# A change to a kernel

A Trainium2 kernel in raw Bass for eight cores. Each change is traced through the code before it is run; then its result is given, and at the end why.

## The inputs

From the reference program:

~~~python
D_MODEL = 2048
BATCH = 4
SEQ = 4096
DEPTH = 1
N_DIFF_HEADS = 6
HEAD_DIM = 128
V_HEAD_DIM = 2 * HEAD_DIM
ATTN_QK_WIDTH = N_DIFF_HEADS * 2 * HEAD_DIM
ATTN_V_WIDTH = N_DIFF_HEADS * V_HEAD_DIM
LAYER_INDEX = 1
LAMBDA_INIT = 0.8 - 0.6 * math.exp(-0.3 * (LAYER_INDEX - 1))
Q_BLOCK = 128
ROPE_THETA = 500000.0
ROT_DIM = HEAD_DIM // 4
N_FOURIER_GROUPS = 4
FOURIER_GROUP_DIM = 128
FOURIER_WIDTH = N_FOURIER_GROUPS * FOURIER_GROUP_DIM
Q_END = ATTN_QK_WIDTH
K_END = Q_END + ATTN_QK_WIDTH
V_END = K_END + ATTN_V_WIDTH
F_END = V_END + FOURIER_WIDTH
GA_END = F_END + D_MODEL
GF_END = GA_END + D_MODEL
IN_WIDTH = GF_END
D_FF = ((8 * D_MODEL // 3 + 255) // 256) * 256
RMS_EPS = 1e-5
kernel_name = "gated_diffattn_fnet_hybrid_block"
def setup_inputs(seed: int = 0) -> dict:
    key = jax.random.key(seed)
    ks = jax.random.split(key, 16)
    f32 = jnp.float32
    def dense(k, fan_in, fan_out):
        return jax.random.normal(k, (fan_in, fan_out), f32) * fan_in ** -0.5
    return {
        "x": jax.random.normal(ks[0], (BATCH, SEQ, D_MODEL), f32),
        "g_mix": 1.0 + 0.02 * jax.random.normal(ks[1], (D_MODEL,), f32),
        "w_in": dense(ks[2], D_MODEL, IN_WIDTH),
        "lambda_q1": 0.1 * jax.random.normal(ks[3], (HEAD_DIM,), f32),
        "lambda_k1": 0.1 * jax.random.normal(ks[4], (HEAD_DIM,), f32),
        "lambda_q2": 0.1 * jax.random.normal(ks[5], (HEAD_DIM,), f32),
        "lambda_k2": 0.1 * jax.random.normal(ks[6], (HEAD_DIM,), f32),
        "g_subln": 1.0 + 0.02 * jax.random.normal(ks[7], (V_HEAD_DIM,), f32),
        "w_attn_branch": dense(ks[8], ATTN_V_WIDTH, D_MODEL),
        "w_four_branch": dense(ks[9], FOURIER_WIDTH, D_MODEL),
        "w_out": dense(ks[10], D_MODEL, D_MODEL),
        "g_ffn": 1.0 + 0.02 * jax.random.normal(ks[11], (D_MODEL,), f32),
        "w_gate": dense(ks[12], D_MODEL, D_FF),
        "w_up": dense(ks[13], D_MODEL, D_FF),
        "w_down": dense(ks[14], D_FF, D_MODEL),
        "g_final": 1.0 + 0.02 * jax.random.normal(ks[15], (D_MODEL,), f32),
    }
~~~

## The kernel

This version passes the check below. Parts that the changes do not touch are left out, as marked.

~~~python
import contextlib
import math
import numpy as np
import ml_dtypes
import concourse.bass as bass
import concourse.mybir as mybir
from concourse.bass_utils import run_bass_kernel_spmd
F32 = mybir.dt.float32
BF16 = mybir.dt.bfloat16
AF = mybir.ActivationFunctionType
ALU = mybir.AluOpType
AX = mybir.AxisListType
# ... lines 13 to 24 left out
K1 = 1024
# ... lines 26 to 40 left out
    def when(self, *key):
        if self.final:
            return self.sem, self.counts[(self.name, key)]
        return self.sem, 1
# ... lines 45 to 48 left out
class Gate:
# ... lines 50 to 52 left out
    def wait_ge(self, sem, value):
        if self.met.get(sem.name, 0) < value:
            self.met[sem.name] = value
            self.eng.wait_ge(sem, value)
# ... lines 57 to 60 left out
        self.at = lo
# ... lines 62 to 69 left out
def projection_plan():
# ... lines 71 to 73 left out
    def alone(P, ms):
        order.append(('f', P, None))
# ... lines 76 to 89 left out
    order.append(('f', 2, None))
# ... lines 91 to 100 left out
    for x in range(24):
        first.append((0, 17 + x))
        if x < 16:
            first.append((1, x))
    for (lo, hi), steps in ((w1, [(1, s) for s in range(16, 41)]),
# ... lines 106 to 109 left out
        for x, step in enumerate(steps):
            at_slot.setdefault(slots[x * len(slots) // len(steps)], []).append(step)
# ... lines 112 to 117 left out
    def bank(key):
        uses.append(key)
        return len(uses) - 1
    loaded = False
    for i, (kd, P, m) in enumerate(order):
        e = {'kind': kd, 'P': P, 'm': m, 'i': i, 'pre': first if i == 0 else []}
        e['slots'] = [at_slot.get((i, s), []) for s in range(8)]
        if kd == 'f':
            e['w'] = list(range(len(loads), len(loads) + 4))
# ... lines 127 to 131 left out
        elif kd == 'v':
            e['w'] = list(range(len(loads), len(loads) + 4))
# ... lines 134 to 139 left out
            e['out'] = list(range(nout, nout + 4))
# ... lines 141 to 167 left out
        entries.append(e)
# ... lines 169 to 191 left out
def projection_stage(g):
# ... lines 193 to 195 left out
    x_at = {key: n for n, key in enumerate(xs)}
# ... lines 197 to 247 left out
        key = uses[use]
        if key[0] in 'fv':
# ... lines 250 to 274 left out
    def pe(e, w):
        held = []
        def form(steps):
            new = [x for x in steps if x[1] < 16]
            now = held + new[:-1]
            held[:] = new[-1:]
            for P, s in now:
# ... lines 282 to 288 left out
        def prod(u, n, b, first):
# ... lines 290 to 295 left out
            elif n == 4:
# ... lines 297 to 308 left out
        for u in entries:
            P, i = u['P'], u['i']
            form(u['pre'])
            if u['kind'] == 'f':
# ... lines 313 to 326 left out
                continue
            if u['kind'] == 'v':
# ... lines 329 to 348 left out
                continue
# ... lines 350 to 363 left out
    def act(e, w):
        def form(steps):
            for P, s in steps:
                if s == 16:
# ... lines 368 to 370 left out
                    elif P > 0:
# ... lines 372 to 379 left out
                if s >= 16:
                    continue
# ... lines 382 to 384 left out
                else:
                    n = x_at[(P, 's', s)]
# ... lines 387 to 390 left out
                elif P > 0:
                    w.wait_ge(*sq_sum.when(SUMMED_BEFORE[P], s + 14))
                e.activation(out=sqb[s % 2][:], in_=src, func=AF.Square, scale=1.0).then_inc(*squared.mark(P, s))
        def store(u):
            P, i = u['P'], u['i']
            for a in range(2):
# ... lines 397 to 399 left out
                elif u['rope']:
# ... lines 401 to 419 left out
        for u in entries:
            P, i = u['P'], u['i']
            form(u['pre'])
            if u['kind'] == 'f':
# ... lines 424 to 434 left out
                continue
            if u['kind'] == 'v':
# ... lines 437 to 450 left out
                continue
# ... lines 452 to 483 left out
    def dve(e, w):
        def form(steps):
            for P, s in steps:
# ... lines 487 to 490 left out
                if s < 17:
                    continue
                k, part = (s - 17) // 3, (s - 17) % 3
                if P > 0:
                    na, nb = x_at[(P, 'f', k)], x_at[(P, 'f', k + 8)]
# ... lines 496 to 498 left out
                if part == 0:
# ... lines 500 to 510 left out
                    elif P > 0:
# ... lines 512 to 518 left out
                elif part == 1:
# ... lines 520 to 578 left out
        for u in entries:
            P, i = u['P'], u['i']
            form(u['pre'])
            if u['kind'] == 'f':
                form(u['slots'][3])
                continue
            if u['kind'] == 'v':
# ... lines 586 to 591 left out
                continue
# ... lines 593 to 640 left out
    def pool(e, w):
        issued = [0]
        def issue(k):
            for _ in range(k):
# ... lines 645 to 649 left out
                if n >= 6:
# ... lines 651 to 653 left out
                    elif k0 == 'v':
# ... lines 655 to 661 left out
                elif kind == 'v':
# ... lines 663 to 666 left out
    def sp(e, w):
# ... lines 668 to 680 left out
        def form(steps):
            for P, s in steps:
                if s < 16:
                    if P > 0:
                        x_issue(x_at[(P, 's', s)] + 4)
                elif s == 16 and P == 3:
                    w.wait_ge(*r_inv.when(3))
                    e.dma_start(out=g.r_scr, in_=acc[0][0:1, :]).then_inc(*r_out.mark())
                elif s >= 17 and (s - 17) % 3 == 0:
                    if P == 3 and s == 17:
                        w.wait_ge(*formed.when(2, 7, 'b'))
                        w.wait_ge(*r_out.end())
                        e.dma_start(out=acc[0][:], in_=bass.AP(g.r_scr.tensor, 0, [[0, 128], [1, 1024]])).then_inc(*r_in.mark())
                    if P > 0:
                        x_issue(x_at[(P, 'f', (s - 17) // 3)] + 4)
        e.dma_start(out=gm[:], in_=g.g_mix).then_inc(*cst_in.mark(0))
        e.dma_start(out=sg[:], in_=g.sgn).then_inc(*cst_in.mark(1))
        for k in range(16):
            e.dma_start(out=x0[k], in_=g.xT[k, 0]).then_inc(*x0_in[k].mark(k))
        x_issue(4)
        tables_before = None
        for u in entries:
            P, i = u['P'], u['i']
            form(u['pre'])
            if u['kind'] == 'f':
                form(u['slots'][3])
                continue
            if u['kind'] == 'v':
                for t in range(8):
                    form(u['slots'][t])
                if P == 3 and u['m'] == 0:
                    for n in f_outs:
                        w.wait_ge(*stored[n % 4].when(n))
                    w.wait_ge(*formed.end())
                    w.wait_ge(*sq_sum.end())
                    w.wait_ge(*last_product(2))
                    g.attention_preload(e, w)
                continue
            if u['tables']:
                if tables_before is not None:
                    w.wait_ge(*summed.when(tables_before, 'r7'))
                else:
                    w.wait_ge(*formed.when(0, 7, 'b'))
                e.dma_start(out=rpb[:, 0, :], in_=g.rope_c[:, P * 1024:(P + 1) * 1024]).then_inc(*tab_in.mark('c', P, i))
                e.dma_start(out=rpb[:, 1, :], in_=g.rope_s[:, P * 1024:(P + 1) * 1024]).then_inc(*tab_in.mark(P, i))
            if u['rope']:
                tables_before = i
            for s in u['slots']:
                form(s)
    return pe, act, dve, pool, sp
def head_rows(i):
    r = [(2 * (i // 4), (i % 4) * 16, 0, 16), (2 * (i // 4), 64 + (i % 4) * 16, 16, 16)]
    a = i * 96
    got = 0
    while got < 96:
        z, o = (a + got) // 128, (a + got) % 128
        n = min(128 - o, 96 - got)
        r.append((2 * z + 1 if z < 3 else 6 + z - 3, o, 32 + got, n))
        got += n
    return r
def mixing_plan():
    start = {}
    for tb in range(3):
        begin = 32 * (6 * tb + 7) + 29
        for u in range(32):
            t = begin + 6 * u
            if t >= 764:
                t = 768 + 5 * (u - (764 - begin + 5) // 6)
            if t < 796:
                start[tb * 32 + u] = t
    fill = {}
    for n, t in start.items():
        if n % 32 < 16:
            for d, part in ((0, ('a', 0, 6)), (1, ('a', 6, 12)), (3, ('f', 12, 16))):
                fill.setdefault(t + d, []).append((n,) + part)
        else:
            for d, part in ((0, ('o', 0, 6)), (1, ('o', 6, 12)), (2, ('o', 12, 16))):
                fill.setdefault(t + d, []).append((n,) + part)
# ... lines 759 to 765 stand in the diff
            ready = 4 * min(8, (g - 9) // 3 + 1)
            due = 32 if last else max(0, 4 * ((g - 13) // 3 + 1))
            here = []
            while i < 32 and (i < due or (i < ready and load + 2 <= 7)):
                here.append(i)
# ... lines 771 to 799 stand in the diff
    X = [at(f"x{i}", (136 + 4 * i) * K1, [128, 4, 512], BF16) for i in range(2)]
    cdf = at("cdf", 144 * K1, [128, 4, 128], F32)
    cdb = at("cd", 146 * K1, [128, 4, 128], BF16)
# ... lines 803 to 810 stand in the diff
    on = [at(f"on{i}", (64 + 2 * i) * K1, [128, 2, 512], BF16) for i in range(9)]
    yb = at("y", 82 * K1, [128, 4, 512], BF16)
    mT = at("m", 86 * K1, [128, 16, 512], BF16)
    wf = [at(f"w{i}", (102 + 4 * i) * K1, [128, 16, 128], BF16) for i in range(3)]
    gates = [at(f"g{i}", (114 + 2 * i) * K1, [128, 2, 512], BF16) for i in range(2)]
    M1 = at("ma", 118 * K1, [128, 512], F32)
    M2 = at("mb", 120 * K1, [128, 512], F32)
    xr = [at(f"xr{i}", (122 + 2 * i) * K1, [128, 512], F32) for i in range(3)]
    q2b = at("q2", 128 * K1, [128, 512], F32)
    gA = [at(f"ga{i}", (130 + 4 * i) * K1, [128, 4, 512], BF16) for i in range(2)]
    ln = [at(f"ln{i}", (138 + 2 * i) * K1, [128, 512], F32) for i in range(2)]
    rho = at("rho", 142 * K1, [128, 512], BF16)
    oo = at("oo", 144 * K1, [128, 2, 512], F32)
    sq = at("sq", 148 * K1, [128, 2, 512], BF16)
    rstd = at("rstd", 150 * K1, [128, 512], F32)
    rr = at("rr", 196 * K1, [128, 512], F32)
    ones = at("ones", 198 * K1, [128, 128], BF16)
    epsb = at("eps", 198 * K1 + 256, [128, 1], F32)
    lam_s = at("lams", 198 * K1 + 288, [128, 8], F32)
    gsb = at("gs", 198 * K1 + 320, [128, 2], F32)
    gss = at("gss", 198 * K1 + 352, [128, 2], F32)
    g_ffn_s = g.g_ffn_s = at("gffn", CST, [128, 16], F32)
    g_fin_s = g.g_fin_s = at("gfin", CST + 64, [128, 16], F32)
    ones_f = g.ones_f = at("onesf", CST + 256, [128, 128], F32)
    Rb = g.Rb = at("R", CST + 1024, [128, 4, 512], F32)
    eps_s = g.eps_s = epsb
    psc = [g.ps[:, 2 * i:2 * i + 2, :] for i in range(2)]
    pacc = pb[4:6]
    psm = pb[6]
    pab = pb[0:4]
    py = pb[4:6]
    k_in = [dsig(f"k_in{i}") for i in range(6)]
    v_in = [dsig(f"v_in{i}") for i in range(6)]
    q_in = [dsig(f"q_in{i}") for i in range(2)]
    lam_ld = dsig("lam_ld")
    f_in = dsig("f_in")
    cd_in = dsig("cd_in")
    t_in = [[dsig(f"t_in{i}{v}") for v in range(2)] for i in range(2)]
    y_out = dsig("y_out")
    y_in = dsig("y_in")
    conv = dsig("conv")
    wr = g.wr = [nc.alloc_sbuf_tensor_at(f"e_w{i}", [128, 16, 128], BF16, offset=BASE + 152 * K1 + i * 4 * K1) for i in range(6)]
    w_in = g.w_in = [dsig(f"e_w_in{i}") for i in range(6)]
    wf_in = [dsig(f"wf_in{i}") for i in range(3)]
    gate_in = [dsig(f"gate_in{i}") for i in range(2)]
    xr_in = [dsig(f"xr_in{i}") for i in range(3)]
    x2_out = [dsig(f"x2_out{i}") for i in range(3)]
    cst_in = dsig("e_cst_in")
    lam_dve = sig("lam_dve")
    lam_exp = sig("lam_exp")
    scored = sig("scored")
    exped = sig("exped")
    combed = sig("combed")
    valued = sig("valued")
    group = sig("group")
    ones_mm = sig("ones_mm")
    lned = sig("lned")
    ratio = sig("ratio")
    ratio_exp = sig("ratio_exp")
    inv = sig("inv")
    scaled = sig("scaled")
    sqd = sig("sqd")
    ss_mm = sig("ss_mm")
    root = sig("root")
    normed = sig("normed")
    cd_cast = sig("cd_cast")
    pos = sig("pos")
    half = sig("half")
    folded = sig("folded")
    chan = sig("chan")
# ... lines 881 to 889 left out
    g.cst_in, g.valued, g.scored, g.x2_out, g.product_mix = cst_in, valued, scored, x2_out, product
# ... lines 891 to 896 left out
    for t in sorted(fill):
        for (n, kind, k0, k1) in fill[t]:
            if k0 == 0 or kind == 'f':
                seq7.append((n, kind))
    n_mid = len(start)
    g.tail_w = list(range(n_mid, 128))
    tail_keys = [('o', n) for n in range(n_mid, 96)] + [('f', 96), ('f', 97), ('f', 98)]
    for dc in range(16):
        tail_keys.append(('a', 96 + dc))
        if dc < 13:
            tail_keys.append(('f', 99 + dc))
        if dc == 1:
            tail_keys += [('R', 0), ('R', 1)]
    for dc in range(16):
        tail_keys.append(('o', 112 + dc))
        if dc == 3:
            tail_keys.append(('R', 2))
# ... lines 914 to 920 left out
        kind, dc = key
# ... lines 922 to 946 left out
    def pe(e, w):
# ... lines 948 to 970 left out
        def score(s, x):
# ... lines 972 to 977 left out
            elif s > 0:
# ... lines 979 to 983 left out
        def ones_product(s, t):
            w.wait_ge(*group.when(s, t))
            if t == 4 and s >= 2:
                w.wait_ge(*root.when('ln', s - 2))
            elif t == 4:
                w.wait_ge(*lned.when(s, 0))
            elif t == 0 and s > 0:
# ... lines 991 to 1006 left out
        def value(s, i):
            j = i // 4
            piece = 8 * s + j
            w.wait_ge(*combed.when(s, j))
# ... lines 1011 to 1013 left out
            elif i == 0:
                w.wait_ge(*scaled.when(s - 1))
            for d in range(2):
                ins = e.matmul(pacc[d][:], lhsT=vh[piece % 6][:, i % 4, d * 128:(d + 1) * 128], rhs=pg[place[s][j]][:, i % 4, :], start=i == 0, stop=i == 31, skip_group_check=True)
            if i % 4 == 3:
                ins.then_inc(*valued.mark(s, j))
# ... lines 1020 to 1054 left out
        for p in range(25):
            for x in range(32):
# ... lines 1057 to 1067 left out
                for (n, kind, k0, k1) in fill.get(t, []):
# ... lines 1069 to 1074 left out
                    elif kind == 'f':
# ... lines 1076 to 1078 left out
                for s, i in vals.get(t, []):
                    value(s, i)
        for key in tail_keys:
            kind, n = key
            if kind == 'R':
                inv_rms(n)
                continue
# ... lines 1086 to 1091 left out
            elif kind == 'a':
# ... lines 1093 to 1095 left out
    def act(e, w):
# ... lines 1097 to 1107 left out
            for im in range(2):
                w.wait_ge(*chan.when(u, im))
                e.copy(out=y_all[:, 2 * rb + im, q, :], in_=py[im][:]).then_inc(*ycopy.mark(u, im))
        def exponent(s, x):
            n = x // 2
            w.wait_ge(*scored.when(s, x))
            if x % 2 == 0:
                if s == 0 and n == 12:
                    w.wait_ge(*y_out.end())
                rel = before[s][n]
                if rel is not None and rel[0] == 'combed':
                    w.wait_ge(*combed.when(rel[1], rel[2]))
                elif rel is not None:
                    w.wait_ge(*valued.when(rel[1], rel[2]))
            c2 = x % 2 * 2
            e.activation(out=pg[place[s][n]][:, c2:c2 + 2, :], in_=psc[x % 2][:, :, :], func=AF.Exp, scale=scale).then_inc(*exped.mark(s, x))
        def log_sum(s, c):
            w.wait_ge(*ones_mm.when(s, 4 * c + 3))
            if s > 0:
                w.wait_ge(*ratio.when(s - 1, 'rho'))
            e.activation(out=ln[c][:], in_=psm[:], func=AF.Ln, scale=1.0).then_inc(*lned.mark(s, c))
        def ratio_of(s):
            w.wait_ge(*ratio.when(s, 'd'))
            e.activation(out=ln[1][:], in_=ln[1][:], func=AF.Exp, scale=1.0).then_inc(*ratio_exp.mark(s))
        def inverse(s):
            if s > 0:
                w.wait_ge(*scaled.when(s - 1))
            w.wait_ge(*lned.when(s, 0))
            e.activation(out=rr[:], in_=ln[0][:], func=AF.Exp, scale=-1.0).then_inc(*inv.mark(s))
        def rms(s):
            w.wait_ge(*ss_mm.when(s))
            w.wait_ge(*lam_dve.when('eps'))
            if s > 0:
                w.wait_ge(*normed.when(s - 1))
            e.activation(out=rstd[:], in_=psm[:], func=AF.Ln, scale=1.0 / 256.0, bias=epsb[:, 0:1]).then_inc(*root.mark('ln', s))
            w.wait_ge(*root.when('ln', s))
            e.activation(out=rstd[:], in_=rstd[:], func=AF.Exp, scale=-0.5).then_inc(*root.mark('exp', s))
        def square(n):
            tb, _, dc = unit_kind(n)
            m = tb * 16 + dc
            w.wait_ge(*resid.when(n))
            if dc == 0:
                e.activation(out=Rb[:, tb, :], in_=xr[m % 3][:], func=AF.Square, scale=1.0).then_inc(*sq_done.mark(tb, 0, dc))
            else:
                if dc > 1:
                    w.wait_ge(*ssq.when(tb, 0, dc - 1))
                elif tb > 0:
                    w.wait_ge(*ssq.when(tb - 1, 0, 15))
                e.activation(out=q2b[:], in_=xr[m % 3][:], func=AF.Square, scale=1.0).then_inc(*sq_done.mark(tb, 0, dc))
        def inv_rms(tb):
            w.wait_ge(*rs_mm.when(tb, 0))
            e.activation(out=Rb[:, tb, :], in_=pb[tail_bank[('R', tb)]][:], func=AF.Ln, scale=1.0 / D, bias=eps_s[:, 0:1]).then_inc(*rs_act.mark('ln', tb, 0))
            w.wait_ge(*rs_act.when('ln', tb, 0))
            e.activation(out=Rb[:, tb, :], in_=Rb[:, tb, :], func=AF.Exp, scale=-0.5).then_inc(*rs_act.mark('exp', tb, 0))
        for u in range(8):
            halves(u)
            if u > 0:
                outputs(u - 1)
        outputs(7)
        w.wait_ge(*folded.end())
        squares = {start[n] + 4: n for n in start if n % 32 >= 16}
        for p in range(25):
            for x in range(32):
                t = 32 * p + x
                if p < 24:
                    exponent(p, x)
                if p == 0 and x == 16:
                    w.wait_ge(*lam_dve.when('sums'))
                    e.activation(out=lam_s[:, 2:4], in_=lam_s[:, 0:2], func=AF.Exp, scale=1.0).then_inc(*lam_exp.mark())
                if x == 3 and p > 0:
# ... lines 1178 to 1184 stand in the diff
                if x == 24 and p >= 2:
                    rms(p - 2)
                if t in squares:
                    square(squares[t])
        for key in tail_keys:
            kind, n = key
            if key == ('a', 96):
                rms(23)
            if kind == 'R':
                inv_rms(n)
            elif kind == 'o':
                square(n)
    def dve(e, w):
        for s in g.stage_a_done + g.stage_a_stored:
            w.wait_ge(*s.end())
        def fold(u):
            for v in range(2):
                n = u * 4 + v * 2
                w.wait_ge(*pos.when(u, v, 0))
                w.wait_ge(*half.when(u, v))
                if u >= 2:
                    w.wait_ge(*chan.when(u - 2, 1))
                e.tensor_tensor(out=X[u % 2][:, v, :], in0=pab[n % 4][:], in1=a2[u % 2][:, v, :], op=ALU.add)
                e.tensor_tensor(out=X[u % 2][:, 2 + v, :], in0=pab[n % 4][:], in1=a2[u % 2][:, v, :], op=ALU.subtract).then_inc(*folded.mark(u, v))
        def tree(s, t):
            lo, hi = pg[place[s][2 * t]], pg[place[s][2 * t + 1]]
            w.wait_ge(*exped.when(s, 4 * t + 3))
            old = 8 * s + t - 2
            if old >= 0:
                w.wait_ge(*ones_mm.when(old // 8, old % 8))
            if not summed_once(s, t):
                e.tensor_tensor(out=gA[t % 2][:], in0=lo[:], in1=hi[:], op=ALU.add).then_inc(*group.mark(s, t))
                return
            e.tensor_tensor(out=gA[t % 2][:], in0=lo[:], in1=hi[:], op=ALU.add).then_inc(*group.mark(s, t, 'half'))
            w.wait_ge(*group.when(s, t, 'half'))
            e.tensor_tensor(out=gA[t % 2][:, 0:2, :], in0=gA[t % 2][:, 0:2, :], in1=gA[t % 2][:, 2:4, :], op=ALU.add).then_inc(*group.mark(s, t))
        def ratio_log(s):
            w.wait_ge(*lned.when(s, 1))
            e.tensor_tensor(out=ln[1][:], in0=ln[0][:], in1=ln[1][:], op=ALU.subtract).then_inc(*ratio.mark(s, 'd'))
        def ratio_scale(s):
            w.wait_ge(*ratio_exp.when(s))
            w.wait_ge(*lam_dve.when('lam'))
            e.tensor_scalar(out=rho[:], in0=ln[1][:], scalar1=lam_s[:, 5:6], scalar2=None, op0=ALU.mult).then_inc(*ratio.mark(s, 'rho'))
        def combine_maps(s, j):
            one, two = pg[place[s][j]], pg[place[s][8 + j]]
            w.wait_ge(*ratio.when(s, 'rho'))
            e.tensor_tensor(out=two[:], in0=two[:], in1=rho[:].unsqueeze(1).broadcast_to([128, 4, 512]), op=ALU.mult).then_inc(*combed.mark(s, j, 'scaled'))
            w.wait_ge(*combed.when(s, j, 'scaled'))
            e.tensor_tensor(out=one[:], in0=one[:], in1=two[:], op=ALU.add).then_inc(*combed.mark(s, j))
        def rescale(s):
            w.wait_ge(*inv.when(s))
            w.wait_ge(*valued.when(s, 7))
            if s > 0:
                w.wait_ge(*sqd.when(s - 1))
                w.wait_ge(*normed.when(s - 1))
            for j in range(2):
                ins = e.tensor_tensor(out=oo[:, j, :], in0=pacc[j][:], in1=rr[:], op=ALU.mult)
            ins.then_inc(*scaled.mark(s))
        def normalise(s):
            tb, h = s // 6, s % 6
            w.wait_ge(*root.when('exp', s))
            w.wait_ge(*scaled.when(s))
            if s >= 9:
                w.wait_ge(*product.when('a', (s - 9) // 6 * 32 + 15))
            for j in range(2):
                ins = e.scalar_tensor_tensor(out=on[s % 9][:, j, :], in0=oo[:, j, :], scalar=gss[:, j:j + 1], in1=rstd[:], op0=ALU.mult, op1=ALU.mult)
            ins.then_inc(*normed.mark(s))
        def gate_attn(n, bank):
            tb, _, dc = unit_kind(n)
            c = tb * 16 + dc
            w.wait_ge(*gate_in[c % 2].when(c))
            w.wait_ge(*product.when('a', n))
            if c > 0:
                w.wait_ge(*merged.when('m', n - 1 if dc else n - 17))
            e.tensor_tensor(out=M1[:], in0=bank[:], in1=gates[c % 2][:, 0, :], op=ALU.mult).then_inc(*merged.mark('a', n))
        def gate_four(n, bank):
            tb, _, dc = unit_kind(n)
            c = tb * 16 + dc
            w.wait_ge(*gate_in[c % 2].when(c))
            w.wait_ge(*product.when('f', n))
            e.tensor_tensor(out=M2[:], in0=bank[:], in1=gates[c % 2][:, 1, :], op=ALU.mult).then_inc(*merged.mark('f', n))
            w.wait_ge(*merged.when('f', n))
# ... lines 1267 to 1272 stand in the diff
            m = tb * 16 + dc
            w.wait_ge(*product.when('o', n))
            w.wait_ge(*xr_in[m % 3].when(m))
            e.tensor_tensor(out=xr[m % 3][:], in0=bank[:], in1=xr[m % 3][:], op=ALU.add).then_inc(*resid.mark(n))
        def square_sum(n):
            tb, _, dc = unit_kind(n)
            if dc == 0:
                return
            w.wait_ge(*sq_done.when(tb, 0, dc))
            if dc > 1:
                w.wait_ge(*ssq.when(tb, 0, dc - 1))
            e.tensor_tensor(out=Rb[:, tb, :], in0=Rb[:, tb, :], in1=q2b[:], op=ALU.add).then_inc(*ssq.mark(tb, 0, dc))
        e.memset(ones[:], 1.0).then_inc(*lam_dve.mark('ones'))
        e.memset(epsb[:], EPS).then_inc(*lam_dve.mark('eps'))
        e.memset(ones_f[:], 1.0).then_inc(*cst_set.mark(0))
        w.wait_ge(*cd_in.end())
        e.tensor_copy(out=cdb[:], in_=cdf[:]).then_inc(*cd_cast.mark())
        for u in range(8):
            fold(u)
        w.wait_ge(*lam_ld.end())
        e.tensor_tensor(out=lam_w[:, 0, :], in0=lam_in[:, 0, :], in1=lam_in[:, 1, :], op=ALU.mult).then_inc(*lam_dve.mark('m0'))
        e.tensor_tensor(out=lam_w[:, 1, :], in0=lam_in[:, 2, :], in1=lam_in[:, 3, :], op=ALU.mult).then_inc(*lam_dve.mark('m1'))
        w.wait_ge(*lam_dve.when('m1'))
        e.reduce_sum(out=lam_s[:, 0:1], in_=lam_w[:, 0, :], axis=AX.X).then_inc(*lam_dve.mark('s0'))
        e.reduce_sum(out=lam_s[:, 1:2], in_=lam_w[:, 1, :], axis=AX.X).then_inc(*lam_dve.mark('sums'))
        e.tensor_scalar(out=gss[:], in0=gsb[:], scalar1=1.0 - LAMBDA_INIT, scalar2=None, op0=ALU.mult).then_inc(*lam_dve.mark('gss'))
        w.wait_ge(*lam_dve.when('gss'))
        w.wait_ge(*chan.end())
        w.wait_ge(*cst_in.end())
        first, second, outs, sums = {}, {}, {}, {}
        for n, t in start.items():
            if n % 32 < 16:
                first[t + 2], second[t + 4] = n, n
            else:
                outs[t + 3], sums[t + 5] = n, n
        for p in range(25):
            for x in range(32):
                t = 32 * p + x
                if t in sums:
                    square_sum(sums[t])
                if t in first:
                    gate_attn(first[t], pb[7])
                if t in second:
                    gate_four(second[t], pb[7])
                if t in outs:
                    residual(outs[t], pb[7])
                if p == 0 and x == 20:
                    w.wait_ge(*lam_exp.when())
                    e.tensor_tensor(out=lam_s[:, 4:5], in0=lam_s[:, 3:4], in1=lam_s[:, 2:3], op=ALU.subtract).then_inc(*lam_dve.mark('d'))
                    w.wait_ge(*lam_dve.when('d'))
# ... lines 1323 to 1329 stand in the diff
                if x == 4 and p > 0:
                    ratio_scale(p - 1)
                if x >= 4 and x % 3 == 1 and x <= 25 and p > 0:
                    combine_maps(p - 1, (x - 4) // 3)
                if x >= 5 and x % 4 == 1 and p < 24:
                    tree(p, x // 4 - 1)
                if x == 27 and p >= 2:
                    normalise(p - 2)
        for n in range(n_mid, 96):
            residual(n, pb[tail_bank[('o', n)]])
            square_sum(n)
        rescale(23)
        normalise(23)
        for dc in range(16):
            gate_attn(96 + dc, pb[tail_bank[('a', 96 + dc)]])
            gate_four(96 + dc, pb[tail_bank[('f', 96 + dc)]])
            if dc in (5, 8, 11, 14):
                g.h_form(e, w, 0, dc // 3 - 1)
        for dc in range(16):
            residual(112 + dc, pb[tail_bank[('o', 112 + dc)]])
            square_sum(112 + dc)
            if dc in (2, 5, 8, 11):
                g.h_form(e, w, 0, 4 + dc // 3)
    def load_tail(e, w, i):
        if i >= 6:
            old = n_mid + i - 6
            if old % 32 < 16:
                w.wait_ge(*product.when('f', old))
            w.wait_ge(*product.when('o' if old % 32 >= 16 else 'a', old))
        e.dma_start(out=wr[i % 6][:], in_=g.w_scr[(n_mid + i) % 32]).then_inc(*w_in[i % 6].mark(i))
    g.load_tail = load_tail
    def tail_read(n):
        return product.when('o' if n % 32 >= 16 else 'a', n)
    g.tail_read = tail_read
    def pool(e, w):
        def squares(s):
            w.wait_ge(*scaled.when(s))
            if s > 0:
                w.wait_ge(*ss_mm.when(s - 1))
            for j in range(2):
                ins = e.tensor_tensor(out=sq[:, j, :], in0=oo[:, j, :], in1=oo[:, j, :], op=ALU.mult)
            ins.then_inc(*sqd.mark(s))
        for p in range(26):
            if p < 7:
                w.wait_ge(*scored.when(p, 0))
                for i in range(max(0, 5 * p - 3), 5 * p + 2):
                    e.dma_start(out=g.w_scr[i], in_=g.w_af[i] if i < 16 else g.w_o[i - 16]).then_inc(*conv.mark(i))
            if p == 24:
                w.wait_ge(*scored.end())
                for i in range(4):
                    load_tail(e, w, i)
            if p >= 2:
                squares(p - 2)
            if p == 24:
                w.wait_ge(*valued.end())
                load_tail(e, w, 4)
                load_tail(e, w, 5)
    def load_table(e, rb, v):
        src = g.dft_c if v == 0 else g.dft_s
        for k0 in range(0, 16, 8):
            e.dma_start(out=tab[rb][v][:, k0:k0 + 8, :], in_=src[k0 * 128:k0 * 128 + 1024, rb * 512:(rb + 1) * 512].rearrange("(k p) n -> p k n", p=128)).then_inc(*t_in[rb][v].mark(k0))
    def preload(e, w):
        for c0 in range(0, 16, 8):
            e.dma_start(out=fsb[:, c0:c0 + 8, :], in_=g.f_scr[c0 * 128:(c0 + 8) * 128, :].rearrange("(c p) n -> p c n", p=128)).then_inc(*f_in.mark(c0))
        load_table(e, 0, 0)
        load_table(e, 0, 1)
        load_table(e, 1, 0)
    g.attention_preload = preload
    def sp(e, w):
        for s in g.stage_a_done + g.stage_a_stored:
            w.wait_ge(*s.end())
        def load_k(y):
            s, p = y // 8, y % 8
            h, qb = steps[s]
            if y >= 6:
                old = y - 6
                w.wait_ge(*scored.when(old // 8, old % 8 * 4 + 3))
            col = p % 4 * 1024
            for (m, o, p0, n) in head_rows(2 * h + p // 4):
                e.dma_start(out=kT[y % 6][p0:p0 + n, :], in_=g.k_scr[m, o:o + n, col:col + 1024]).then_inc(*k_in[y % 6].mark(y))
        def load_v(y):
            s, j = y // 8, y % 8
            h, qb = steps[s]
            if y >= 6:
                old = y - 6
                w.wait_ge(*valued.when(old // 8, old % 8))
            e.dma_start(out=vh[y % 6][:], in_=g.v_scr[h, :, 4 * j:4 * j + 4, :]).then_inc(*v_in[y % 6].mark(y))
        def load_q(s):
            h, qb = steps[s]
            if s >= 2:
                w.wait_ge(*scored.when(s - 2, 31))
            for c in range(2):
                for (m, o, p0, n) in head_rows(2 * h + c):
                    e.dma_start(out=qh[s % 2][p0:p0 + n, c, :], in_=g.q_scr[m, o:o + n, qb * 512:(qb + 1) * 512]).then_inc(*q_in[s % 2].mark(s))
        def load_w(n):
            if n >= 3:
                old = n - 3
# ... lines 1427 to 1432 stand in the diff
            tb, dc = c // 16, c % 16
            if c >= 2:
                w.wait_ge(*merged.when('f', (c - 2) // 16 * 32 + (c - 2) % 16))
            e.dma_start(out=gates[c % 2][:, 0, :], in_=g.ga_scr[tb, :, dc, :]).then_inc(*gate_in[c % 2].mark(c))
            e.dma_start(out=gates[c % 2][:, 1, :], in_=g.gf_scr[tb, :, dc, :]).then_inc(*gate_in[c % 2].mark(c))
        def load_x(m):
            tb, dc = m // 16, m % 16
            if m >= 3:
                w.wait_ge(*x2_out[m % 3].when(m - 3))
                old = m - 3
                w.wait_ge(*sq_done.when(old // 16, 0, old % 16))
            e.dma_start(out=xr[m % 3][:], in_=g.xT[dc, tb // 2, :, tb % 2 * 512:tb % 2 * 512 + 512]).then_inc(*xr_in[m % 3].mark(m))
        def store_x2(m):
            tb, dc = m // 16, m % 16
            w.wait_ge(*resid.when(tb * 32 + 16 + dc))
            e.dma_start(out=g.x2_scr[dc, tb], in_=xr[m % 3][:]).then_inc(*x2_out[m % 3].mark(m))
        def load_y(tb):
            if tb > 0:
                w.wait_ge(*product.when('f', tb * 32 - 17))
            e.dma_start(out=yb[:], in_=g.y_scr[tb]).then_inc(*y_in.mark(tb))
        e.dma_start(out=cdf[:], in_=g.dft_cd).then_inc(*cd_in.mark())
        load_table(e, 1, 1)
        load_q(0)
        for y in range(5):
            load_k(y)
        e.dma_start(out=lam_in[:].rearrange("p a b -> p (a b)"), in_=bass.AP(g.lams.tensor, 0, [[0, 128], [1, 512]])).then_inc(*lam_ld.mark(0))
        e.dma_start(out=gsb[:], in_=g.g_sub).then_inc(*lam_ld.mark(1))
        e.dma_start(out=g_ffn_s[:], in_=g.g_ffn).then_inc(*cst_in.mark(0))
        e.dma_start(out=g_fin_s[:], in_=g.g_final).then_inc(*cst_in.mark(1))
        w.wait_ge(*pos.end())
        for y in range(6):
# ... lines 1464 to 1470 stand in the diff
            if af:
                g_at.setdefault(t - 7, []).append(tb * 16 + dc)
                if dc == 0:
                    y_at[t - 5] = tb
            else:
                x_at.setdefault(t - 7, []).append(tb * 16 + dc)
                s_at.setdefault(t + 5, []).append(tb * 16 + dc)
        for p in range(25):
            for x in range(32):
# ... lines 1480 to 1489 stand in the diff
                    load_w(n)
                if t in y_at:
                    load_y(y_at[t])
                for c in g_at.get(t, []):
                    load_gates(c)
                for m in s_at.get(t, []):
                    store_x2(m)
                for m in x_at.get(t, []):
                    load_x(m)
        for m in range(n_mid - 48, n_mid - 45):
            load_x(m)
        for m in range(n_mid - 48, 48):
            store_x2(m)
            load_x(m + 3)
        load_y(3)
        load_gates(48)
        load_gates(49)
        for dc in range(16):
            if dc < 14:
                load_gates(50 + dc)
            if dc in (4, 7, 10, 13):
                g.h_load(e, w, 0, dc // 3 - 1)
        for dc in range(16):
            store_x2(48 + dc)
            if dc < 13:
                load_x(51 + dc)
            if dc in (1, 4, 7, 10):
                g.h_load(e, w, 0, 4 + dc // 3)
    return pe, act, dve, pool, sp
def channel_stage(g):
    nc, sig, dsig, pb = g.nc, g.sig, g.dsig, g.pb
    def at(name, off, shape, dt):
        return nc.alloc_sbuf_tensor_at("e_" + name, shape, dt, offset=BASE + off)
    g_ffn_s, g_fin_s, eps_s, ones_f, Rb = g.g_ffn_s, g.g_fin_s, g.eps_s, g.ones_f, g.Rb
    htmp = at("ht", 188 * K1, [128, 2, 512], BF16)
    h_ops = at("h", 0, [128, 7, 8, 512], BF16)
    hx = [at(f"hx{i}", 56 * K1 + i * 2 * K1, [128, 512], F32) for i in range(4)]
    Xb = [at(f"X{i}", 56 * K1 + i * 2 * K1, [128, 512], F32) for i in range(2)]
    Yb = [at(f"Y{i}", 60 * K1 + i * 2 * K1, [128, 512], F32) for i in range(2)]
    Zb = [at(f"Z{i}", 190 * K1 + i * 2 * K1, [128, 512], F32) for i in range(2)]
    vb = [at(f"v{i}", 190 * K1 + i * 2 * K1, [128, 512], F32) for i in range(2)]
    q3b = [at(f"q3{i}", 194 * K1 + i * 2 * K1, [128, 512], F32) for i in range(2)]
    fb = [at(f"fin{i}", 194 * K1 + i * 2 * K1, [128, 512], F32) for i in range(2)]
    wc = [at(f"c{i}", 176 * K1 + i * 2 * K1, [128, 8, 128], BF16) for i in range(7)]
    aT = at("a", 64 * K1, [128, 44, 1024], BF16)
    x3T = at("x3", 0, [128, 16, 1024], F32)
    w_in, wr = g.w_in, g.wr
    hx_in = [dsig(f"hx_in{i}") for i in range(4)]
    v_in = [dsig(f"e_v_in{i}") for i in range(2)]
    x3_out = [dsig(f"x3_out{i}") for i in range(2)]
    fin_in = [dsig(f"fin_in{i}") for i in range(2)]
    fin_out = [dsig(f"fin_out{i}") for i in range(2)]
    last_out = dsig("last_out")
    product = sig("e_product")
    sq_done, ssq, rs_mm, rs_act, x2_out = g.sq_done, g.ssq, g.rs_mm, g.rs_act, g.x2_out
    formed = sig("e_formed")
    combined = sig("e_combined")
    summed = sig("e_summed")
    copied = sig("e_copied")
    silu = sig("silu")
    down = sig("down")
    final = sig("final")
    uses = {}
    frees = []
    def plan_use(key, signal, event):
        uses[key] = len(frees)
        frees.append((signal, event))
    for hf in range(2):
        for ff in range(44):
# ... lines 1559 to 1564 left out
        for dc in range(16):
# ... lines 1566 to 1571 left out
    def bank_free(key):
        if uses[key] < 8:
            return g.tail_release([k for k in g.tail_keys if g.tail_bank[k] == uses[key]][-1])
        signal, event = frees[uses[key] - 8]
        return signal.when(*event)
    wq = []
    wat = {}
    def plan_w(key, src, kn):
        wat[key] = len(wq)
        wq.append((src, kn, key))
# ... lines 1582 to 1587 left out
        for dc in range(16):
# ... lines 1589 to 1600 left out
    def pe(e, w):
# ... lines 1602 to 1605 left out
        def prod(hf, ff, n, b, first):
# ... lines 1607 to 1610 left out
            elif n == 4:
# ... lines 1612 to 1648 left out
    def act(e, w):
# ... lines 1650 to 1654 left out
        for hf in range(2):
# ... lines 1656 to 1670 left out
            for dc in range(16):
                for j in range(2):
# ... lines 1673 to 1677 left out
                    else:
                        if dc > 1:
                            w.wait_ge(*ssq.when(tb, 1, dc - 1))
                        elif hf == 1:
# ... lines 1682 to 1787 left out
    def pool(e, w):
        for n, (src, kn, key) in enumerate(wq):
            if n < 6:
                continue
            elif n < len(g.tail_w):
                g.load_tail(e, w, n)
                continue
            else:
                old = wq[n - 6][2]
                if old[0] == 'x':
                    w.wait_ge(*g.tail_read(old[1]))
                elif old[0] == 'd':
                    w.wait_ge(*product.when('d', old[1], old[2], 1))
                else:
                    w.wait_ge(*combined.when(comb_no(old[1], old[2], 6)))
                    w.wait_ge(*product.when(old[1], old[2], 3 if old[0] == 'g' else 4))
            e.dma_start(out=wr[n % 6][:, 0:kn, :], in_=src).then_inc(*w_in[n % 6].mark(n))
    def h_load(e, w, p, k):
        for kk in (k, k + 8):
            for j in range(2):
# ... lines 1808 to 1811 left out
                elif p == 0:
                    w.wait_ge(*g.valued.end())
# ... lines 1814 to 1817 left out
    def sp(e, w):
        for hf in range(2):
# ... lines 1820 to 1830 left out
            for dc in range(16):
                for j in range(2):
# ... lines 1833 to 1835 left out
                    elif hf == 0:
# ... lines 1837 to 1858 left out
def program(counts, final):
# ... lines 1860 to 1897 left out
    with contextlib.ExitStack() as st:
        g.ps = st.enter_context(nc.psum_tensor("ps", [128, 8, 512], F32))
        g.pb = [g.ps[:, i, :] for i in range(8)]
        g.sig = lambda name: Signal(st.enter_context(nc.semaphore("s_" + name)), name, 1, counts, final)
# ... lines 1902 to 1937 left out
def host_tables(e):
# ... lines 1939 to 1943 left out
    flip = np.where((np.arange(S_FULL) // 512) % 2 == 1, sg, 1.0).astype(np.float32)
# ... lines 1945 to 1972 left out
def make_in_maps(x, g_mix, w_in, lambda_q1, lambda_k1, lambda_q2, lambda_k2, g_subln,
# ... lines 1974 to 1993 left out
    for c in range(8):
# ... lines 1995 to 1999 left out
        in_maps.append(m)
    return in_maps
_NC_CACHE = {}
def kernel(**inputs):
# ... lines 2004 to 2007 left out
    res = run_bass_kernel_spmd(nc, in_maps, core_ids=list(range(8)))
# ... lines 2009 to 2013 left out
~~~

## The check

Each version is built for the chip and then run in the instruction-level simulator with its race detector on. The run must end, and the outputs must be finite and agree with the reference within bounds. A version can fail by a data race, a semaphore race, a deadlock, NaN or inf, wrong values, a read of memory that it has not written, or a refusal by the build. The simulator fills memory that was never written with NaN and refuses most reads of bytes that still belong to an earlier tile.

## Change 1, to the kernel above

~~~diff
--- before.py
+++ after.py
@@ -759,7 +759,11 @@
     vals = {}
     for s in range(24):
         i = 0
-        for g in range(9, 35):
+        if s < 5:
+            for i in range(32):
+                vals.setdefault(32 * (s + 1) + 13 + min(i, 29), []).append((s, i))
+            continue
+        for g in range(9 if s > 5 else 13, 35):
             t = 32 * (s + 1) + g
             last = g == (34 if s < 23 else 31)
             load = 2 + sum(k1 - k0 for (_, _, k0, k1) in fill.get(t, []))
@@ -771,29 +775,32 @@
                 i += 1
                 load += 2
             vals.setdefault(t, []).extend((s, x) for x in here)
-    place = [list(range(16))]
-    spare = [16, 17, 18, 19]
-    before = [[None] * 16]
-    freed = [None] * 4
-    turn = [('combed', 0), ('combed', 1), ('valued', 0)]
-    for j in range(2, 7):
-        turn += [('combed', j), ('valued', j - 1)]
-    for s in range(1, 24):
-        old = place[-1]
-        where = lambda x: old[x[1] + (8 if x[0] == 'combed' else 0)]
-        now = spare + [where(x) for x in turn[:12]]
-        rel = freed + [(x[0], s - 1, x[1]) for x in turn[:12]]
-        left = [('valued', 5), ('combed', 7), ('valued', 6), ('valued', 7)]
-        spare = [where(x) for x in left]
-        freed = [(x[0], s - 1, x[1]) for x in left]
-        place.append(now)
-        before.append(rel)
-    return start, fill, vals, place, before
+    done = {}
+    for t in sorted(vals):
+        for x, i in vals[t]:
+            if i % 4 == 3:
+                done[(x, i // 4)] = t
+    pool = [(-1, n, None) for n in range(27)]
+    place, before = [], []
+    for s in range(24):
+        if s == 5:
+            pool = [entry for entry in pool if entry[1] < 20]
+        place.append([])
+        before.append([])
+        for n in range(16):
+            pool.sort(key=lambda entry: entry[:2])
+            at, group, event = pool.pop(0)
+            place[s].append(group)
+            before[s].append(event)
+        for j in range(8):
+            pool.append((32 * (s + 1) + 6 + 3 * j, place[s][8 + j], ('combed', s, j)))
+            pool.append((done[(s, j)] + 1, place[s][j], ('valued', s, j)))
+    return start, fill, vals, place, before, done
 def mixing_stage(g):
     nc, sig, dsig, pb = g.nc, g.sig, g.dsig, g.pb
     def at(name, off, shape, dt):
         return nc.alloc_sbuf_tensor_at("c_" + name, shape, dt, offset=BASE + off)
-    start, fill, vals, place, before = mixing_plan()
+    start, fill, vals, place, before, done = mixing_plan()
     fsb = at("f", 0, [128, 16, 512], BF16)
     tab = [[at(f"t{i}{v}", (16, 32, 170, 112)[2 * i + v] * K1, [128, 16, 512], BF16) for v in range(2)] for i in range(2)]
     a2 = [at(f"a{i}", (128 + 4 * i) * K1, [128, 2, 512], F32) for i in range(2)]
@@ -803,8 +810,8 @@
     lam_in = at("lam", 147 * K1, [128, 4, 128], F32)
     lam_w = at("lamw", 149 * K1, [128, 2, 128], F32)
     y_all = at("y_all", 48 * K1, [128, 4, 4, 512], BF16)
-    p_at = [4 * i for i in range(16)] + [168, 172, 188, 192]
-    pg = [at(f"p{i}", p_at[i] * K1, [128, 4, 512], BF16) for i in range(20)]
+    p_at = [4 * i for i in range(16)] + [168, 172, 188, 192] + [86 + 4 * i for i in range(7)]
+    pg = [at(f"p{i}", p_at[i] * K1, [128, 4, 512], BF16) for i in range(27)]
     kT = [at(f"k{i}", (152 + 2 * i) * K1, [128, 1024], BF16) for i in range(6)]
     qh = [at(f"q{i}", (164 + 2 * i) * K1, [128, 2, 512], BF16) for i in range(2)]
     vh = [at(f"v{i}", (176 + 2 * i) * K1, [128, 4, 256], BF16) for i in range(6)]
@@ -1178,7 +1185,7 @@
                     log_sum(p - 1, 1)
                 if x == 4 and p > 0:
                     ratio_of(p - 1)
-                if x == 6 and p > 0:
+                if x == (14 if p < 8 else 6) and p > 0:
                     inverse(p - 1)
                 if x == 22 and p < 24:
                     log_sum(p, 0)
@@ -1267,6 +1274,8 @@
             w.wait_ge(*merged.when('a', n))
             if tb > 0:
                 w.wait_ge(*product.when('o', tb * 32 - 1))
+            elif dc == 0:
+                w.wait_ge(*valued.when(4, 7))
             e.tensor_tensor(out=mT[:, dc, :], in0=M1[:], in1=M2[:], op=ALU.add).then_inc(*merged.mark('m', n))
         def residual(n, bank):
             tb, _, dc = unit_kind(n)
@@ -1323,7 +1332,7 @@
                     e.tensor_scalar(out=lam_s[:, 5:6], in0=lam_s[:, 4:5], scalar1=-LAMBDA_INIT, scalar2=None, op0=ALU.add).then_inc(*lam_dve.mark('lam'))
                 if x == 0 and p > 0:
                     tree(p - 1, 7)
-                if x == 2 and p >= 2:
+                if x == (11 if p < 7 else 6 if p == 7 else 2) and p >= 2:
                     rescale(p - 2)
                 if x == 3 and p > 0:
                     ratio_log(p - 1)
@@ -1427,6 +1436,8 @@
                 w.wait_ge(*product.when('o' if old % 32 >= 16 else 'a', old))
                 if old % 32 < 16:
                     w.wait_ge(*product.when('f', old))
+            else:
+                w.wait_ge(*valued.when(4, 7))
             w.wait_ge(*conv.end())
             e.dma_start(out=wf[n % 3][:], in_=g.w_scr[n % 32]).then_inc(*wf_in[n % 3].mark(n))
         def load_gates(c):
@@ -1464,7 +1475,9 @@
             load_v(y)
         w.wait_ge(*ycopy.end())
         e.dma_start(out=g.y_scr.rearrange("t p q n -> p t q n"), in_=y_all[:]).then_inc(*y_out.mark())
-        w_at, g_at, y_at, x_at, s_at = {}, {}, {}, {}, {}
+        w_at, g_at, y_at, x_at, s_at, v_at = {}, {}, {}, {}, {}, {}
+        for y in range(6, 192):
+            v_at.setdefault(done[((y - 6) // 8, (y - 6) % 8)] + 1, []).append(y)
         for n, t in start.items():
             tb, af, dc = unit_kind(n)
             w_at.setdefault(t - 14, []).append(n)
@@ -1480,10 +1493,8 @@
                 t = 32 * p + x
                 if x % 4 == 1 and 8 * p + x // 4 + 5 < 192:
                     load_k(8 * p + x // 4 + 5)
-                if x >= 13 and x % 3 == 1 and p > 0 and 8 * p + (x - 13) // 3 - 2 < 192:
-                    load_v(8 * p + (x - 13) // 3 - 2)
-                if x == 2 and p > 1 and 8 * p - 3 < 192:
-                    load_v(8 * p - 3)
+                for y in v_at.get(t, []):
+                    load_v(y)
                 if x == 2 and p + 1 < 24:
                     load_q(p + 1)
                 for n in w_at.get(t, []):
~~~

### Trace

1. Hunks in order.
- `mixing_plan`: for s < 5 the value steps sit at 32(s+1)+13+min(i,29). For s = 5 they start at g = 13, for later s at g = 9.
- `place`/`before` now come from a time-sorted pool of 27 groups, cut to groups below 20 at s = 5. `done` is new.
- `p_at`/`pg`: groups 20..26 at 86..114 KiB.
- ACT: `inverse` at x = 14 for p < 8.
- DVE `gate_four`: first write of `mT` waits `valued` (4,7). `rescale` at x = 11 for p < 7, x = 6 for p = 7, else 2.
- SP: `load_w` for n < 3 waits `valued` (4,7); `load_v` is placed by `done`.

2. Do the new groups overlap live bytes? `mT` holds 86..102, `wf` 102..114, and `tab[1][1]` 112..128, so group 26 (110..114) shares 2 KiB with a table. ACT starts exponents only after `w.wait_ge(*folded.end())`. The fold waits `pos` and `half`, so the table products precede; DVE itself waited for stage A. Groups 20..26 are dropped at s = 5. They have no users after s = 4, and the last values of s = 4, which mark `valued` (4,7), wait `combed` (4,7), which follows the trees and exponents. `mT` and `wf` wait `valued` (4,7), at t = 160+42 = 202, while the first `wf` load is at t = 253-14 = 239. This closes.

3. Value, rescale and inverse order. `value(s,0)` waits `scaled(s-1)`: for s ≤ 5 it is at x = 13 of period s+1, with `rescale(s-1)` at x = 11 there, after the last value of s-1 at x = 10. For s = 6, `rescale(5)` is at p = 7, x = 6, before g = 9; the last value of s = 5 comes no later than g = 34, x = 2. `inverse(p-1)` at x = 14 follows `rescale(p-2)` at 11 (6 for p = 7). At p = 8 the pair is 2 and 6. `rr` is protected by `scaled`, and `ln[0]` is next written at x = 22. The squares product on `psm` is in left-out lines; `rms` reads it at x = 24, and `t == 4` of `ones_product` waits `root`, so it belongs after the first log at x = 22. These pairs show no crossing.

4. `load_v`: y goes at done(y-6)+1 and waits `valued` of y-6. Slot y % 6 is the same one, and the order over y stays increasing. y = 6 goes at 32+16+1 = 49, y = 191 after (23,1). The initial loop covers 0..5. Closed.

5. The allocator, by hand. For s < 5, `done` offsets from 32(s+1) for j = 0..7 are 16, 20, 24, 28, 32, 36, 40, 42. A valued release is one later; combed releases are 6+3j.
- s = 0: groups 0..15.
- s = 1: 16..26, then 8(38), 9(41), 10(44), 11(47), 0(49).
- s = 2: 12, 1, 13, 14, 2, 15, 3, 4 as ones; 5, 24, 6, 25, 7, 26, 8, 16 as twos.
- s = 3: 9, 10, 17, 11, 18, 0, 19, 20; then 21, 5, 22, 24, 23, 6, 25, 12.
- s = 4: 7, 1, 26, 8, 13, 16, 14, 2; then 15, 21, 3, 5, 4, 22, 24, 9.
Each release time up to here lies before the exponent that takes the group (at 32s+2n); for example s = 4, n = 15 takes group 9 (145) at t = 158.

6. s = 5, after the cut to 20 groups, by release time: 6(149), 10(149), 17(153), 12(155), 11(157), 18(161), 0(165), 15(166), 19(169), 3(172), 5(175), 7(177), 4(178), 1(181), 9(187), 8(189). The demands are 160+2n; the tightest are n = 14 (187 at 188) and n = 15 (189 at 190), both met. Left over: 13(193), 16(197), 14(201), 2(203), released by `valued` (4,4), (4,5), (4,6) and (4,7).

7. s = 6 starts at t = 192. Releases of s = 5 start at 198 (group 19, `combed` (5,0)) and its valued ones come later: `value` (5,·) begins at t = 192+13 = 205. So the sort gives n = 0: group 13(193), n = 1: group 16(197), n = 2: group 19(198), n = 3: group 3(201). Nothing in `pool.pop(0)` compares the release time with 32s+2n; the question is whether a late group only stalls ACT or closes a cycle.

8. n = 0: `exponent(6,0)` waits `valued` (4,4), whose last matmul i = 19 is at t = 160+13+19 = 192. PE reaches it without needing psc[0] again until x = 2. This only stalls.

9. n = 1: `exponent(6,2)` waits `valued` (4,5). Its mark is on i = 23, at t = 160+13+23 = 196, which is p = 6, x = 4. ACT reads `psc[x % 2]`, two buffers, so `score(6,4)` overwrites psc[0], which `exponent(6,2)` has still to read. It must wait `exped` (6,2); the score's own wait is left out, but without it the scores would be overwritten. In the PE loop the body after the left-out lines is the `fill` loop and then `for s, i in vals.get(t, []): value(s, i)`, the last thing in a step. The score call can only be in the lines before, so at t = 196 `score(6,4)` precedes `value(4,23)`; scoring ahead would make it worse.

10. Cycle: `score(6,4)` on PE waits for `exped` (6,2). ACT holds `exponent(6,2)` on `valued` (4,5). That increment belongs to a matmul behind `score(6,4)` on the same PE queue. The Trainium skill's TensorE page states that matmuls start and complete in program order and only weight loads are pulled ahead, so `value(4,23)` cannot overtake. No other instruction raises `valued`.

11. Was the earlier layout safe here? It took `('valued', 7)` of s-2 at n = 3, x = 6, while every value list ended by g = 34, x = 2. The late schedule of s = 4, ending at x = 10, broke that slack at the change from 27 to 20 groups.

12. Remaining s = 6 places: n = 4, group 14 by `valued` (4,6) at x = 8 against exponent x = 8, and n = 5, group 2 by `valued` (4,7) at x = 10 against x = 10, would only stall. n = 3 waits `combed` (5,1), issued by DVE at x = 7 for an exponent at x = 6; before it DVE needs only `exped` (6,3) for `tree(6,0)`. These do not matter once step 10 holds.

13. Weighing: overlaps, V loads and the moved rescale close. The s = 6, n = 1 placement gives a cycle between PE and ACT that does not depend on timing; the unseen links are the score's own wait and the position of the score call within the step. The forecast is a hang at period 6, with no earlier race found.

Verdict before the run: it deadlocks (chance of passing: 10 in 100).

### Result

The version deadlocked.

~~~text
DeadlockException: Deadlock detected!
simulate(): machine quiescent with 5 timeline(s) still parked — deadlock:
  Core 0: PE waits for ACT, ACT waits for PE.
  Core 0: PE is stuck at I-8594 (EventSemaphore, just before kernel.py:989): s_exped (Sem190) is 194 and must be >= 195. ACT I-26174 (Activation, kernel.py:1130) would add 1, but comes 1 instruction after I-26173, where ACT is stuck; 573 more instructions would add to it.
  Core 0: ACT is stuck at I-26173 (EventSemaphore, just before kernel.py:1130): s_valued (Sem192) is 37 and must be >= 38. PE I-8598 (Matmult, kernel.py:1024) would add 1, but comes 4 instructions after I-8594, where PE is stuck; 154 more instructions would add to it.
  Core 0: SP is stuck at I-38726 (EventSemaphore, just before kernel.py:1425): s_valued (Sem192) is 37 and must be >= 38. PE I-8598 (Matmult, kernel.py:1024) would add 1, but comes 4 instructions after I-8594, where PE is stuck; 154 more instructions would add to it.
  Core 0: DVE is stuck at I-31531 (EventSemaphore, just before kernel.py:1230): s_lned (Sem195) is 11 and must be >= 12. ACT I-26178 (Activation, kernel.py:1135) would add 1, but comes 5 instructions after I-26173, where ACT is stuck; 36 more instructions would add to it.
  Core 0: PL is stuck at I-37342 (EventSemaphore, just before kernel.py:1379): s_scaled (Sem199) is 4 and must be >= 5. DVE I-31560 (TensorTensor, kernel.py:1248) would add 1, but comes 29 instructions after I-31531, where DVE is stuck; 19 more instructions would add to it.
~~~

## Trying a fix

Step 10 found it: PE's count 195 of `s_exped` is (6,2), and ACT's count 38 of `s_valued` is (4,5), marked behind PE's stuck wait. A repair must bring forward the last s = 4 values, since `mT` and `wf` reclaim the seven extra groups.

~~~diff
--- before.py
+++ after.py
@@ -762,5 +762,5 @@
         if s < 5:
             for i in range(32):
-                vals.setdefault(32 * (s + 1) + 13 + min(i, 29), []).append((s, i))
+                vals.setdefault(32 * (s + 1) + 13 + (min(i, 29) if s < 4 else i * 3 // 4), []).append((s, i))
             continue
         for g in range(9 if s > 5 else 13, 35):
~~~

Period 6 now starts with releases 188, 191, 194, 197 against demands 192, 194, 196, 198. This also removes a hidden cycle: `exponent(6,4)` waited for `combed` (5,0), which needs `ratio_of(5)`, later on ACT. `value(4,4j)` at 173+3j follows `combed` at 164+3j. Later releases stay at or before their demands: `due` bounds each piece by 13+3j. Left-out waits in the tail and unseen uses of `psm` remain the risk. Chance of passing: 86 in 100.

The patched version passed the check.

It was not run on a chip. The patch cures the fault without added waits, giving up part of the later pacing: the values of s = 4 end at t = 196, not 202. "must bring forward" is too strong: s = 5 ends at t = 223, before the first `wf` load at 239, so a cut at s = 6 was open too, with the two new waits moved to `valued` (5,7) (recounted). `pool.pop(0)` still compares no release with its demand.

## Why change 1 failed

The rule: PE must issue a release by `valued` no later than the step before the score that waits for the held exponent, so for an exponent at T the mark belongs at T+1 or earlier. It comes from the values' printed place at the end of a PE step, from the message, which puts PE's stuck score wait 4 instructions before the mark (the score call itself is in left-out lines), and from the TensorE page's program order. Before the change, values ended by g = 34. ACT is strict FIFO, so a chip would hang too (not run).

The trace in hindsight. Steps 7 to 10 decided it, and the message confirms them. Steps 9 and 10 rested on the score's left-out wait and its place in the loop; the message settles both.

One step is false. Step 12 says that before `combed` (5,1) "DVE needs only `exped` (6,3) for `tree(6,0)`". DVE also needs `lned` (5,1), `ratio_exp` (5) and, for `tree(6,0)`, `ones_mm` (5,6); the message shows DVE stuck on `lned` at 12, which is (5,1). The verdict does not rest on it.

Step 12 also leaves out n = 2, which would close the second cycle that the forecast of the try names; the first run stops before reaching it. By recount the patched version moves `combed` (5,0) to n = 4, x = 8, after `ratio_of(5)` at x = 4. The recount of the group lists in steps 5 to 7 agrees.

To carry over. When a plan shrinks a buffer pool or delays its releases, compare for each reuse the step of the releasing instruction with the step that takes the buffer. If the release, or anything it waits for, sits on its queue behind the taker or behind an instruction that waits for the taker, it is a cycle.
